# A change to a kernel

A Trainium2 kernel in raw Bass. Each change is traced through the code before it is run; then its result is given, and at the end why.

## The inputs

From the reference program:

~~~python
D_MODEL = 1024
BATCH = 1
SEQ = 256
DEPTH = 2
HEAD_DIM = 64
ROPE_THETA = 10000.0
RMS_EPS = 1e-6
N_BRANCH = 3
A_HEADS = 6
A_WIDTH = A_HEADS * HEAD_DIM
A_BLOCK = 256
A_TOPK = 3
A_QCHUNK = 32
B_HEADS = 6
B_WIDTH = B_HEADS * HEAD_DIM
B_KV_DIM = HEAD_DIM
B_TOPK = 256
B_IDX_HEADS = 4
B_IDX_DIM = HEAD_DIM
B_QCHUNK = 128
C_GROUPS = ((128, 1), (512, 4), (2048, 16))
C_SLOTS = 4
C_HEADS = C_SLOTS * len(C_GROUPS)
C_WIDTH = C_SLOTS * HEAD_DIM
C_BLOCK = 128
IN_SPLITS = (A_WIDTH, A_WIDTH, A_WIDTH, A_WIDTH,
             B_WIDTH, B_KV_DIM, B_KV_DIM, B_WIDTH, B_IDX_HEADS * B_IDX_DIM, B_IDX_DIM, B_IDX_HEADS,
             C_HEADS * HEAD_DIM, C_HEADS * HEAD_DIM, C_HEADS * HEAD_DIM, C_WIDTH,
             N_BRANCH * D_MODEL)
IN_WIDTH = sum(IN_SPLITS)
IN_OFFSETS = tuple(int(o) for o in np.cumsum(IN_SPLITS)[:-1])
CTX_LEN = 256
GRID_W = 64
N_MIXERS = 2
FFN_DIM = 2816
N_FOURIER_GROUPS = 4
FOURIER_GROUP_DIM = D_MODEL // N_FOURIER_GROUPS
N_MOD = 9
def setup_inputs(seed=0):
    out = dict(first_inputs(seed))
    for name, value in second_inputs(seed + 1).items():
        if name != "x":
            out[name + "_2"] = value
    return out
def setup_inputs(seed=0):
    import zlib
    import numpy as np
    out = dict(_drawn_inputs(seed))
    spreads = {}
    factors = {'norm_g': 3.55,
     'final_norm_g': 2.718,
     'ada_b_2': 3.807,
     'norm_g_2': 5.257,
     'final_g_2': 7.962,
     'four_b_2': 55.212}
    for name, (base, spread) in spreads.items():
        noise = np.random.default_rng([zlib.crc32(name.encode()), seed]).standard_normal(out[name].shape)
        drawn = base * np.exp(spread * noise) if base else spread * noise
        out[name] = jnp.asarray(drawn.astype(out[name].dtype))
    for name, factor in factors.items():
        out[name] = (out[name] * factor).astype(out[name].dtype)
    return out
~~~

## The kernel

This version passes the check below. Parts that the changes do not touch are left out, as marked.

~~~python
from contextlib import ExitStack, contextmanager
import numpy as np
import concourse.bass as bass
from concourse import mybir
F32 = mybir.dt.float32
F32R = mybir.dt.float32r
F16 = mybir.dt.float16
BF16 = mybir.dt.bfloat16
ACT = mybir.ActivationFunctionType
ALU = mybir.AluOpType
AX_X = mybir.AxisListType.X
P = 128
D = 1024
KT = D // P
T = 256
# ... lines 16 to 31 left out
LINE = 16
# ... lines 33 to 36 left out
WD = tuple((k * P, 0) for k in DOWN)
WD_LAST = tuple((k * P, LINE) for k in DOWN)
BINS = T + 1
EVEN, ODD = T // 2 + 1, T // 2 - 1
# ... lines 41 to 43 left out
UNSCALED = 2 * RING
RH = 4
RDV = 512
ADA = 9 * KT
HALF = KT // 2 * P
PAIRS = FT
CLASSIC = 2
NS = PAIRS - CLASSIC
# ... lines 52 to 65 left out
T_LOWS_BY_POOL = ((1, 0), (3, 0), (3, 1), (1, 1))
# ... lines 67 to 69 left out
QK, VN, GATE, MIXG, BR, OUT = 24, 12, 8, 24, 8, 8
# ... lines 71 to 73 left out
ADA_L = QK // 2
ADA_F = 40
ADA_H = LAYERS * ADA_L
# ... lines 77 to 79 left out
MASK = {("tri", 0): (0, 128), ("d4", 0): (128, 128), ("d16", 0): (256, 128),
# ... lines 81 to 136 left out
COLS = {}
# ... lines 138 to 153 left out
def turns(eng, count, *tallies):
    kept = [(t, t.base, t.n) for t, _ in tallies]
    with eng.Fori(0, count) as i:
# ... lines 157 to 162 left out
def program(nc, xT_d, cols_d, cond_d, ada_d, w1_d, wv_d, wu_d, wd_d, w2_d, rope_d, mask_d, ident_d, identb_d,
            dft_d, rope2_d, dist_d, mid_d, out_d):
    with ExitStack() as ctx:
# ... lines 166 to 235 left out
        y = a1("y", [P, TT, D])
        picked = a1("picked", [P, 3 * P], BF16)
        rope_rs = a1("rope_rs", [P, 2, T])
        ada = at("ada", [P, 2, D], F32, x_at + 4 * KT * T)
        ada_prod = at("ada_prod", [P, D], F32, sq_at)
# ... lines 241 to 269 left out
        mid_w = a3("mid_w", [P, D])
        mid_wh = a3("mid_w_high", [P, D], F32R)
        mid_wl = a3("mid_w_low", [P, D], F32R)
        middle = a3("middle", [P, 2 * EVEN])
        middle_hi = a3("middle_high", [P, 2 * EVEN], F32R)
        middle_lo = a3("middle_low", [P, 2 * EVEN], F32R)
# ... lines 276 to 285 left out
        fin = at("final", [P, TT, D], F32, h_at)
# ... lines 287 to 359 left out
        middle_copied = sem("middle_copied")
        mid_in = sem("mid_in")
        mid_high = sem("mid_high")
# ... lines 363 to 412 left out
        st_sum = sem("weight_sums_made")
# ... lines 414 to 472 left out
        def gated_tile(f):
            at_ = RDV * (f // 4) + T * (f % 2)
            return tuple(gated_both[:, 2 * part + f % 4 // 2, at_:at_ + T] for part in range(2))
# ... lines 476 to 488 left out
        def st_base(f):
            return 6 * NS * f
# ... lines 491 to 507 left out
        def _(e):
            xT = xT_d.rearrange("(k p) t -> p k t", p=P)
            e.dma_start(cols[:, :], cols_d).then_inc(cols_in, 16)
            def chunk(m, j, widths, src, row):
                e.wait_ge(lo_done, m + 1)
                at_ = sum(w for w, _ in widths[0:j]) if widths is WD else 0
                w = widths[j][0]
                e.dma_start(raw[:, j, 0:w], src[bass.ds(row, 1), :, at_:at_ + w].rearrange("a p n -> p (a n)"))\
                    .then_inc(landed[j], 16)
            def load(m0, n, widths, src, first):
                with e.Fori(0, n // RING) as i:
                    for j in range(RING):
                        chunk(m0 + RING * i + j, j, widths, src, first + (i if widths is WD else RING * i + j))
            def ada_row(r, slot):
                e.wait_ge(ada_done, r + 1)
                e.dma_start(ada[:, slot, :], ada_d[bass.ds(r, 1)].rearrange("a p n -> p (a n)"))\
                    .then_inc(ada_landed[slot], 16)
# ... lines 525 to 547 left out
            for L in range(LAYERS):
                m0, d0, _, _ = of_layer("qk", L)
                w0, r0 = per * L, ADA_L * L
# ... lines 551 to 554 left out
                            e.dma_start(x[:, 0, 2 * k:2 * k + 2, :], xT[:, 2 * k:2 * k + 2, 0:T]).then_inc(x_in[k], 16)
                if L:
                    e.wait_ge(ada_done, 2 + r0)
                e.dma_start(ada[:, :, :], cond_d).then_inc(cond_in, 16)
                if L == 0:
                    for dst, src in ((rope[:, :, :], rope_d.rearrange("p (a t) -> p a t", a=2)),
                                     (ident[:, :], ident_d), (identb[:, :], identb_d), (mask[:, :], mask_d)):
                        e.dma_start(dst, src).then_inc(consts_in, 16)
# ... lines 563 to 570 stand in the diff
                            e.wait_ge(c_silu, 2 * L + slot + 1)
                            ada_row(r0 + slot, slot)
                m1 = m0 + QK
# ... lines 574 to 581 stand in the diff
                load(m1 + VN, 2 * RING, W8, w1_d, w0 + QK)
                if L == LAYERS - 1:
                    e.wait_ge(ada_done, 2 + ADA_H)
                    e.dma_start(x[:, 1, :, :], xT[:, :, T:2 * T]).then_inc(context_in, 16)
                load(m1 + VN + 2 * RING, MIX + BR + OUT - 2 * RING, W8, w1_d, w0 + QK + 2 * RING)
            def unit(f, u, b, buffers):
                h = u // FFN_ROWS if isinstance(u, int) else 0
                e.wait_ge(ada2_done, UNIT_ROWS * f + u + 1)
# ... lines 590 to 592 left out
            def ffn(f):
# ... lines 594 to 596 left out
                if f == ADA_FFNS:
                    load(m1, 2 * NS, W8, wu_d, row0 + 2 * CLASSIC)
# ... lines 599 to 606 left out
                e.wait_ge(chunk_done, 1 + m0 + 2 * CLASSIC)
                for q in range(2):
                    unit(f, 2 + q, 2 + q, ada_up)
                def pair(n, par):
                    for j, ready, count in ((2 * par, lo_a12, NS * f + n - 1), (2 * par + 1, st_copy, 5 * (NS * f + n - 1))):
                        e.wait_ge(ready, count)
                        e.dma_start(raw[:, j, :], wu_d[bass.ds(row0 + 2 * CLASSIC + 2 * n + j % 2, 1), :, :]
                                    .rearrange("a p n -> p (a n)")).then_inc(landed[j], 16)
                    for q in range(2):
                        unit(f, 2 * n + q, 2 * par + q, ada_up)
                e.wait_ge(st_sum, 4 * NS * f + 4)
                with e.Fori(1, NS // 2) as i:
                    for par in range(2):
                        pair(2 * i + par, par)
                d0 = later[f"down{f}"][0]
                def down_load(o, j):
                    at_ = sum(w for w, _ in WD[0:j])
                    w = WD[j][0]
                    e.dma_start(raw[:, j, 0:w], wd_d[KT * f + o, :, at_:at_ + w]).then_inc(landed[j], 16)
                for j in range(RING):
                    p = NS * f + NS - 2 + j // 2
                    if j % 2 == 0:
                        e.wait_ge(lo_a12, p + 1)
# ... lines 630 to 646 left out
                                u += 1
                        if o + 2 < KT:
                            e.wait_ge(lo_done, d0 + RING * (o + 2) + j + 1)
                            down_load(o + 2, j)
            ffn(0)
            load(later["four"][0], RING, W8, w2_d, 0)
            e.wait_ge(chunk_done, 1 + later["down0"][0] + RING * KT - RING + 1)
            e.dma_start(dft[:, :, :], dft_d[:, 0:2 * BINS].rearrange("p (a t) -> p a t", a=2)).then_inc(tables_in, 16)
# ... lines 655 to 661 stand in the diff
            ffn(1)
            ffn(2)
            load(later["rq"][0], RING, W8, w2_d, KT)
            e.wait_ge(chunk_done, 1 + later["down2"][0] + RING * KT)
            e.dma_start(dist[:, :, :, :], dist_d.rearrange("p (a b t) -> p a b t", a=2, b=4)).then_inc(ret_tables_in, 16)
            e.dma_start(rope2[:, :, :], rope2_d.rearrange("p (a t) -> p a t", a=2)).then_inc(ret_tables_in, 16)
            load(later["rq"][0] + RING, 64 - RING, W8, w2_d, KT + RING)
            ffn(3)
            out_rows = out_d.rearrange("(a p) n -> p a n", p=P)
            for b in range(2):
                for tt, ready in ((0, rows_by_dve), (1, rows_by_act)):
                    part = slice(D // 2 * b, D // 2 * b + D // 2)
# ... lines 674 to 677 left out
        def _(e):
            n_sq, n_scaled, n_shifted = Tally(), Tally(), Tally()
            def split(lap, mm, c, width):
# ... lines 681 to 683 left out
                w, at_ = width
                e.activation(wh[:, c % RING, at_:at_ + w], raw[:, c % RING, 0:w], ACT.Copy).then_inc(hi_done, 1)
            def four_split(c):
                e.wait_ge(four_sum, c + 1)
                e.wait_ge(chunk_done, 1 + later["four"][0] + c - RING + 1)
                e.activation(wh[:, c % RING, 0:CW], four_sums(c), ACT.Copy).then_inc(hi_done, 1)
# ... lines 690 to 729 left out
            e.activation(spare[:, 5:6], eps[:, :], ACT.Copy).then_inc(emptied_a, 4)
            e.wait_ge(cols_in, 16)
            def plain_high(L, k):
                e.activation(hh[:, k, T:2 * T], xk(k, 1)[:, 0, :], ACT.Copy, scale=col("norm_g", L * KT + k))\
# ... lines 734 to 751 left out
            def std(bank):
                e.wait_ge(sq_summed, n_sq())
                e.activation(ps[:, bank, 0:T], ps[:, bank, 0:T], ACT.Sqrt, bias=eps[:, :], scale=1.0 / D)\
# ... lines 755 to 767 left out
            def turned_by_act(n):
# ... lines 769 to 771 left out
                e.activation(pq[:, b, tt, g, :], ps[:, n % 4, 0:BINS], ACT.Copy).then_inc(f1_by_act, 1)
# ... lines 773 to 801 left out
            for L in range(LAYERS):
# ... lines 803 to 805 left out
                def roots(k):
# ... lines 807 to 809 left out
                    e.activation(rs_token[:, :], ps[:, 6, 0:TT], ACT.Sqrt, bias=eps[:, :], scale=1.0 / D)
                    e.activation(ps[:, 7, 0:T], ps[:, 7, 0:T], ACT.Sqrt, bias=eps[:, :], scale=1.0 / D)\
# ... lines 812 to 828 left out
                for c in range(AHEAD, VN + AHEAD):
                    split(lap_of[0] + c // RING, m0 + c, c, WV[0] if c < VN else W8[0])
                    if 0 <= c - TILES_FROM < KT // 2:
                        for k in (2 * (c - TILES_FROM), 2 * (c - TILES_FROM) + 1):
                            e.wait_ge(scaled, n_scaled())
                            e.activation(hh[:, k, 0:T], ps[:, 6 + k % 2, 0:T], ACT.Copy).then_inc(norm_hi, 1)
# ... lines 835 to 865 left out
                for u in range(NU):
# ... lines 867 to 877 left out
                    e.activation(probT[u % 2][:, 0:w], ps[:, 3:5, :].rearrange("p a t -> p (a t)")[:, 0:w],
                                 ACT.Copy).then_inc(copied, 1)
# ... lines 880 to 885 left out
                e.activation(hh[:, f, T:2 * T], hn[:, YT_ORDER.index(f) % 2, 0:T], ACT.Copy).then_inc(norm_hi, 1)
                d0 = of_layer("br", L)[1]
                def merged_high(i, j):
                    e.wait_ge(emptied_d, 4 + d0 + RING * i + j + 1)
                    e.activation(flat(hh, RING * i + j, 0, T), hn[:, j % 2, 0:T], ACT.Copy).then_inc(norm_hi, 1)
                phase(laps("br"), W8, W8, merged_high)
                if L < LAYERS - 1:
                    d0 = of_layer("out", L)[1]
                    def next_high(k):
# ... lines 895 to 898 left out
                        e.activation(hh[:, k, T:2 * T], new, ACT.Copy, scale=col("norm_g", (L + 1) * KT + k))\
# ... lines 900 to 903 left out
                        e.activation(xk(k, 1)[:, 0, :], new, ACT.Copy).then_inc(x_copied, 1)
# ... lines 905 to 930 left out
            def up(f, all_split):
# ... lines 932 to 934 left out
                base, c0, p0 = st_base(f), 5 * NS * f, NS * f
                def lap(n):
                    return (m1 + 2 * n) // RING
                def high_of_raw(n, j, h, s, done):
                    e.wait_ge(landed[j], 16 * lap(n) + 16)
                    e.activation(half_slot(wh, s), raw_half(j, h), ACT.Copy).then_inc(done, 1)
# ... lines 941 to 944 left out
                def in_psum_and_high(c, at_c, source, s):
                    if not (isinstance(c, int) and c < 2):
                        e.wait_ge(lo_sum, c0 + c - 1)
                    e.activation(copy_bank(at_c), source, ACT.Copy)
                    e.activation(half_slot(wh, s), source, ACT.Copy).then_inc(st_copy, 1)
                def sum_high(n, par, which):
                    k = (2, 3, 1, 4).index(which)
                    e.wait_ge(st_sum, 4 * p0 + 4 * n + {3: 1, 1: 2, 2: 3, 4: 4}[which])
# ... lines 953 to 957 left out
                def t_highs(*which):
                    for i, part in which:
                        b = slice(2 * part, 2 * part + 2)
                        if i in (1, 3):
                            n = [x[0:2] for x in T_SUMS[f]].index((i, part))
                            e.wait_ge(t_summed_p, 4 * f + n + 1)
                            e.activation(th[i][:, b, :], t_sum[i][:, b, :], ACT.Copy).then_inc(t_high, 1)
                        else:
                            e.wait_ge(t_summed, 4 * f + T_LOWS_BY_DVE.index((i, part)) + 1)
                            e.activation(th[i][:, b, :], both(t_place(part, i), 2), ACT.Copy).then_inc(t_high, 1)
# ... lines 968 to 970 left out
                def keep_p1(par):
                    e.activation(p1s, ps[:, w_bank(par), 0:T], ACT.Copy).then_inc(p1_kept, 1)
                def keep_u2(n, par):
                    e.wait_ge(act_lat, 1 + p0 + n)
                    e.activation(u2s, ps[:, w_bank(par), 0:T], ACT.Copy).then_inc(u2_kept, 1)
                def keep_u4(par):
                    e.activation(u4s, ps[:, w_bank(par), 0:T], ACT.Copy).then_inc(u4_kept, 1)
# ... lines 978 to 985 left out
                def act_high(*tiles):
                    for t in tiles:
                        e.activation(ah[:, act_high_at(t), :], act[:, t, :], ACT.Copy).then_inc(tile_high, 1)
                def psum_and_high(*tiles):
                    for t in tiles:
                        k = LOW_BY_DVE.index(t)
                        if k < 2:
                            e.wait_ge(lo_sum, c0 + 5 * NS)
                        else:
                            e.wait_ge(tile_low_d, len(LOW_BY_DVE) * f + k - 1)
                        e.activation(copy_bank(k), act[:, t, :], ACT.Copy)
# ... lines 997 to 1061 left out
                with e.Fori(0, NS // 2 - 2) as i:
                    for par in (1, 0):
                        iteration(2 * i + 2 - par, par, True)
                iteration(NS - 3, 1, True, (0,))
                iteration(NS - 2, 0, False, (1,))
                def down_split(c):
                    e.wait_ge(landed[c], 16 * ((d0 + c) // RING) + 16)
                    w, at_ = WD[c]
                    e.activation(wh[:, c, at_:at_ + w], raw[:, c, 0:w], ACT.Copy).then_inc(hi_done, 1)
                n = NS - 1
                e.sem_inc(hi_done, 2 * NS)
                e.wait_ge(act_ctx, 1 + p0 + 4 - CLASSIC)
                e.wait_ge(st_copy, c0 + 5 * NS)
# ... lines 1075 to 1100 left out
                e.wait_ge(act_ctx, 1 + p0 + NS - 1)
                psum_and_high(20)
                e.wait_ge(act_ctx, 1 + p0 + NS)
# ... lines 1104 to 1129 left out
            def down(f, steps, after):
# ... lines 1131 to 1143 left out
                with e.Fori(1, n // RING - 2) as i:
# ... lines 1145 to 1172 left out
            up(0, n_split + 2 * KT)
            down(0, half_norms(0, 1, lambda k, q: flat(hf, k, T * q, T), normed, "four", WIDE, range(KT),
                               turned_between), WIDE)
            for n in (9, 11, 13, 15):
                turned_by_act(n)
            for n in range(8):
                b, g = divmod(n, 4)
# ... lines 1180 to 1192 stand in the diff
                e.wait_ge(emptied_d, 4 + later["four"][1] + o + 1)
                if o >= 2:
                    e.wait_ge(four_added, o - 1)
                e.activation(both(ps[:, 4 + o % 2, :], 2), xk(o, 2), ACT.Square).then_inc(four_squared, 1)
            shift = mod_shift(0, 6)
            def before_ffn1(k):
                if k == KT - 1:
# ... lines 1200 to 1241 left out
            def values_out(k):
# ... lines 1243 to 1248 left out
                for tt in range(2 * TT):
                    e.activation(vr[:, tt, RDV * g:RDV * g + RDV], ps[:, rv_bank(g) + tt, :], ACT.Copy, scale=-1.0 / RDV,
# ... lines 1251 to 1268 left out
            def head_high(h):
                for dv in range(4):
                    e.wait_ge(r_scaled, 4 * h + dv + 1)
                    e.activation(gated_tile(4 * h + dv)[0], yr[:, dv, :], ACT.Copy).then_inc(rhi, 1)
# ... lines 1273 to 1293 left out
            def mixed_tile(o):
                new = ps[:, ro_bank(o), 0:T]
                e.wait_ge(mixed_in, o + 1)
                e.activation(hh[:, o, 0:T], new, ACT.Copy, scale=gain[:, 5, o:o + 1, 0]).then_inc(norm_hi, 1)
# ... lines 1298 to 1300 left out
                e.activation(xk(o, 1)[:, 0, :], new, ACT.Copy).then_inc(mixed_copied, 1)
# ... lines 1302 to 1311 left out
            def gained(o):
                e.wait_ge(emptied_d, 4 + d0 + RING * o + RING)
                e.activation(xg[:, o, :], xk(o, 1)[:, 0, :], ACT.Copy, scale=col("final_g_2", o)).then_inc(x_gained, 1)
# ... lines 1315 to 1324 left out
            e.activation(rs[:, 0:TT], ps[:, 6:8, 0:1].rearrange("p a b -> p (a b)"), ACT.Sqrt, bias=eps[:, :],
                         scale=1.0 / D).then_inc(std_done, 1)
            e.wait_ge(root_inverse, 1)
            for b in range(2):
                e.wait_ge(x_turned, KT // 2 * b + KT // 2)
                e.activation(fin[:, 1, D // 2 * b:D // 2 * b + D // 2], ps[:, 4 + b, :], ACT.Copy, scale=rs[:, 1:2])\
                    .then_inc(rows_by_act, 1)
        @block.gpsimd
        def _(e):
# ... lines 1334 to 1342 left out
            def split(mm, c, width):
                e.wait_ge(hi_done, mm + 1)
                w, at_ = width
                e.tensor_tensor(wl[:, c % RING, at_:at_ + w], raw[:, c % RING, 0:w],
                                wh[:, c % RING, at_:at_ + w].bitcast(F32), ALU.subtract).then_inc(lo_done, 1)
# ... lines 1348 to 1367 left out
            for L in range(LAYERS):
# ... lines 1369 to 1372 left out
                def gated_low(f):
                    n = YT_ORDER.index(f)
                    e.wait_ge(norm_hi, n_nhi())
                    e.tensor_tensor(hl[:, f, T:2 * T], hn[:, n % 2, 0:T], hh[:, f, T:2 * T].bitcast(F32),
                                    ALU.subtract).then_inc(norm_split, 1)
# ... lines 1378 to 1401 left out
                def merged_low(i, j):
                    e.wait_ge(norm_hi, n_nhi())
                    e.tensor_tensor(flat(hl, RING * i + j, 0, T), hn[:, j % 2, 0:T],
                                    flat(hh, RING * i + j, 0, T).bitcast(F32), ALU.subtract)\
# ... lines 1406 to 1409 left out
            def strassen_up(f):
                m0 = later[f"up{f}"][0]
                m1, d0 = m0 + 2 * CLASSIC, later[f"down{f}"][0]
                p0 = NS * f
                def added(which, in0, in1, op):
                    e.tensor_tensor(sums[:, which - 1, :], in0, in1, op).then_inc(st_sum, 1)
                def low(s, j, h, done):
                    e.tensor_tensor(half_slot(wl, s), raw_half(j, h), half_slot(wh, s).bitcast(F32), ALU.subtract)\
# ... lines 1418 to 1421 left out
                def sum3(n, par):
# ... lines 1423 to 1425 left out
                    added(3, raw_half(2 * par, 0), raw_half(2 * par + 1, 0), ALU.subtract)
# ... lines 1427 to 1429 left out
                def sum2(n, par):
                    e.wait_ge(st_sum, 4 * (p0 + n) + 2)
                    added(2, sums[:, 0, :], raw_half(2 * par, 0), ALU.subtract)
                def sum4(n, par):
                    sum_free(n, 3)
                    e.wait_ge(st_sum, 4 * (p0 + n) + 3)
                    added(4, raw_half(2 * par, 1), sums[:, 1, :], ALU.subtract)
                def low_a11(n, par):
                    e.wait_ge(st_a11, p0 + n + 1)
                    low(AT_A11, 2 * par, 0, lo_a11)
                def low_a12(n, par):
                    e.wait_ge(st_a12, p0 + n + 1)
                    low(AT_A12, 2 * par, 1, lo_a12)
                def pair(n, par):
                    sum3(n, par)
                    sum1(n, par)
                    sum2(n, par)
                    low_a11(n, par)
                    sum4(n, par)
                    low_a12(n, par)
                def token_sum(i, part, ready):
                    k1, k2 = slice(2 * part, 2 * part + 2), slice(4 + 2 * part, 6 + 2 * part)
# ... lines 1452 to 1454 left out
                    e.tensor_tensor(t_sum[i][:, k1, :], in0, in1, ALU.subtract).then_inc(t_summed_p, 1)
                def token_low(i, part):
                    b = slice(2 * part, 2 * part + 2)
                    e.wait_ge(t_high, 8 * f + T_HIGHS.index((i, part)) + 1)
                    if i == 1:
                        e.wait_ge(t_summed, 4 * f + part + 1)
                    e.tensor_tensor(tl[i][:, b, :], t_sum[i][:, b, :], th[i][:, b, :].bitcast(F32), ALU.subtract)\
                        .then_inc(t_split_p, 1)
                split(m0 + AHEAD, AHEAD, WIDE[AHEAD])
                sum3(0, 0)
                sum1(0, 0)
                sum2(0, 0)
# ... lines 1467 to 1483 stand in the diff
                def tile_lows(*tiles):
                    for t in tiles:
                        e.wait_ge(tile_high, FT * f + t + 1)
                        e.tensor_tensor(al[:, t, :], act[:, t, :], ah[:, act_high_at(t), :].bitcast(F32), ALU.subtract)\
                            .then_inc(tile_low_p, 1)
                tile_lows(0, 1, 2, 3, 4, 6)
                e.sem_inc(lo_done, 2 * NS)
# ... lines 1491 to 1496 left out
            def ffn(f, halves, up, down, after):
                def act_low(i, j):
# ... lines 1499 to 1501 left out
                    e.tensor_tensor(flat(al, 2 * i + j // 2, 0, halves * T), hn[:, j // 2, 0:halves * T],
                                    flat(ah, 2 * i + j // 2, 0, halves * T).bitcast(F32), ALU.subtract)\
# ... lines 1504 to 1515 left out
            def four_weights(c):
# ... lines 1517 to 1522 left out
                e.tensor_tensor(both_halves[:, HALF:CW], raw_half(j, 0), raw_half(j, 1), ALU.subtract).then_inc(four_sum, 1)
            def four_low(c):
                e.wait_ge(hi_done, later["four"][0] + c + 1)
                e.tensor_tensor(wl[:, c % RING, 0:CW], four_sums(c), wh[:, c % RING, 0:CW].bitcast(F32), ALU.subtract)\
                    .then_inc(lo_done, 1)
            ffn(0, 2, WIDE, WD, WIDE)
            for c0 in (0, RING):
                for c in range(c0, c0 + RING):
# ... lines 1531 to 1544 stand in the diff
            ffn(1, 2, WIDE, WD, W8)
            ffn(2, 2, WIDE, WD, W8)
            phase(later["rq"], W8, WIDE)
            phase(later["rk"], WIDE, WIDE)
            phase(later["rv"], WIDE, W8)
            def head_low(h):
                for dv in range(4):
                    f = 4 * h + dv
                    high, low = gated_tile(f)
                    e.wait_ge(rhi, f + 1)
                    e.tensor_tensor(low, yr[:, dv, :], high.bitcast(F32), ALU.subtract).then_inc(rgn, 1)
# ... lines 1556 to 1565 left out
        def _(e):
# ... lines 1567 to 1580 left out
            def plain_low(L, k):
                e.wait_ge(norm_hi, 4 * KT * L + k + 1)
                e.scalar_tensor_tensor(out=hl[:, k, T:2 * T], in0=xk(k, 1)[:, 0, :], scalar=col("norm_g", L * KT + k),
                                       in1=hh[:, k, T:2 * T].bitcast(F32), op0=ALU.mult, op1=ALU.subtract)\
# ... lines 1585 to 1591 left out
            def first_low(c):
                e.wait_ge(hi_done, c + 1)
                e.wait_ge(lo_done, RING + c)
                here = slice(LINE, LINE + CW)
                e.tensor_tensor(wl[:, c, here], raw[:, c, :], wh[:, c, here].bitcast(F32), ALU.subtract)\
# ... lines 1597 to 1610 left out
            def rotate(bank, table, out1, out2, ready, count):
                pair = ps[:, bank:bank + 2, 0:T]
                cs, sn = (table[:, r:r + 1, :].broadcast_to([P, 2, T]) for r in range(2))
                e.tensor_tensor(both(tn[:, 0, :], 2), pair, cs, ALU.mult).then_inc(dve_step, 1)
                e.tensor_tensor(pair, pair, sn, ALU.mult).then_inc(dve_step, 1)
                own(2)
                e.tensor_tensor(out1, tn[:, 0, 0:T], ps[:, bank + 1, 0:T], ALU.subtract).then_inc(dve_step, 1)
# ... lines 1618 to 1644 left out
            def finish_row(l, row):
                r0, b0 = ADA * l + KT * row, COLS["ada_b"][0] + ADA * l + KT * row
                jn, kind = divmod(row, 3)
                for q in range(2):
                    e.tensor_tensor(mod[:, r0:r0 + KT, q], mod[:, r0:r0 + KT, q], cols[:, b0:b0 + KT], ALU.add)\
# ... lines 1650 to 1655 left out
                for q in range(2):
                    if kind == 1:
                        e.scalar_tensor_tensor(out=gain[:, 3 * l + jn, :, q], scalar=1.0, in0=mod[:, r0:r0 + KT, q],
                                               in1=cols[:, k0:k0 + KT], op0=ALU.add, op1=ALU.mult)\
                            .then_inc(dve_step, 1)
                    else:
                        e.tensor_scalar(gate[:, 3 * l + jn, :, q], mod[:, r0:r0 + KT, q],
# ... lines 1663 to 1678 left out
            def low_tile(k, q, shift_of):
                slot = SCALED_AT + n_high.n % 2
                e.wait_ge(norm_hi, n_hi0[0] + n_high() - n_high0[0])
                e.scalar_tensor_tensor(out=hl[:, k, T * q:T * q + T], in0=ps[:, slot, 0:T], scalar=shift_of(k, q),
                                       in1=hh[:, k, T * q:T * q + T].bitcast(F32), op0=ALU.add, op1=ALU.subtract)\
# ... lines 1684 to 1714 left out
            for L in range(LAYERS):
# ... lines 1716 to 1727 left out
                def modulate_pair(i, j):
                    modulate(ADA_L * L + 2 * i + j // 2, ADA_L // 2 * L + i, j // 2)
# ... lines 1730 to 1749 left out
                def normed_low(k):
                    e.wait_ge(norm_hi, h0 + k + 1)
                    e.tensor_tensor(hl[:, k, 0:T], ps[:, 6 + k % 2, 0:T], hh[:, k, 0:T].bitcast(F32), ALU.subtract)\
# ... lines 1753 to 1902 left out
                for k in range(OUT):
# ... lines 1904 to 1909 left out
                    e.scalar_tensor_tensor(out=hl[:, k, T:2 * T], in0=new, scalar=col("norm_g", (L + 1) * KT + k),
                                           in1=hh[:, k, T:2 * T].bitcast(F32), op0=ALU.mult, op1=ALU.subtract)\
# ... lines 1912 to 1939 left out
            e.tensor_scalar(tn[:, 0, 0:T], sums[:, 0:T], EPS / D, EPS * EPS, ALU.mult, ALU.add).then_inc(dve_step, 1)
            own(1)
            e.scalar_tensor_tensor(out=sums[:, T:2 * T], in0=sums[:, T:2 * T], scalar=1.0 / D, in1=tn[:, 0, 0:T],
# ... lines 1943 to 1949 left out
            def up(f):
                m0, d0, _, _ = later[f"up{f}"]
                m1 = m0 + 2 * CLASSIC
                base, c0, p0 = st_base(f), 5 * NS * f, NS * f
                def token_sum(i, part):
                    k1, k2 = slice(2 * part, 2 * part + 2), slice(4 + 2 * part, 6 + 2 * part)
# ... lines 1956 to 1964 left out
                    e.tensor_tensor(both(t_place(part, i), 2), in0, in1, ALU.subtract).then_inc(t_summed, 1)
                def token_low(i, part):
                    b = slice(2 * part, 2 * part + 2)
                    e.wait_ge(t_high, 8 * f + T_HIGHS.index((i, part)) + 1)
                    e.tensor_tensor(tl[i][:, b, :], both(t_place(part, i), 2), th[i][:, b, :].bitcast(F32), ALU.subtract)\
                        .then_inc(t_split, 1)
# ... lines 1971 to 1973 left out
                def low(c, at_c, s):
                    e.wait_ge(st_copy, c0 + c + 1)
                    e.tensor_tensor(half_slot(wl, s), copy_bank(at_c), half_slot(wh, s).bitcast(F32), ALU.subtract)\
                        .then_inc(lo_sum, 1)
                def low_s2(n, par):
                    low(5 * n, 5 * par, AT_S2)
                def low_s3(n, par):
                    low(5 * n + 1, 5 * par + 1, AT_S3)
                def low_s1(n, par):
                    low(5 * n + 2, 5 * par + 2, AT_S1)
                def low_s4(n, par):
                    low(5 * n + 3, 5 * par + 3, AT_S4)
                def low_a22(n, par):
                    low(5 * n + 4, 5 * par + 4, AT_A22)
# ... lines 1988 to 2013 left out
                def tile_lows(tiles):
                    for t in tiles:
                        e.wait_ge(tile_high, FT * f + t + 1)
                        e.tensor_tensor(al[:, t, :], copy_bank(LOW_BY_DVE.index(t)), ah[:, act_high_at(t), :].bitcast(F32),
                                        ALU.subtract).then_inc(tile_low_d, 1)
# ... lines 2019 to 2035 left out
                token_low(2, 0)
                token_low(2, 1)
                classic(0)
                token_low(4, 0)
                token_low(4, 1)
# ... lines 2041 to 2054 left out
                with e.Fori(0, NS // 2 - 1) as i:
# ... lines 2056 to 2059 left out
                n = NS - 1
                finish_pair(n - 1, 0)
                e.wait_ge(act_ctx, 1 + p0 + n)
                e.sem_inc(emptied_d, 2 * NS - RING)
                low_s4(n, 1)
                low_a22(n, 1)
                half_row(n, 1, NS // 2 - 1, 0)
                c22(n)
                half_row(n, 1, NS // 2 - 1, 1)
# ... lines 2069 to 2175 left out
            for n in range(8):
                b, g = divmod(n, 4)
                e.wait_ge(f2_high, 2 * n + 2)
                for (lo, w), to in zip(F2_PARTS, four_places(b)):
                    e.tensor_tensor(four_lo[:, g, to:to + w], ps[:, 4 + (n + (n >= 4)) % 4, lo:lo + w],
                                    four_hi[:, g, to:to + w].bitcast(F32), ALU.subtract).then_inc(f2_split, 1)
            e.tensor_scalar(minus_gate[:, :, :], gate[:, 1, :, :], -1.0, None, ALU.mult).then_inc(dve_step, 1)
            own(1)
            def four_out(o, bank, qs):
                rising, falling = slice(0, EVEN), slice(EVEN, T)
# ... lines 2186 to 2324 left out
            e.tensor_tensor(hl[:, :, T:T + 2], shift6, hh[:, :, T:T + 2].bitcast(F32), ALU.subtract)\
                .then_inc(shift_split, 1)
            for o in range(KT):
# ... lines 2328 to 2333 left out
                e.scalar_tensor_tensor(out=hl[:, o, 0:T], in0=new, scalar=gain[:, 5, o:o + 1, 0],
                                       in1=hh[:, o, 0:T].bitcast(F32), op0=ALU.mult, op1=ALU.subtract)\
# ... lines 2336 to 2374 left out
            def last_low(k):
                e.wait_ge(last_high, k + 1)
                e.scalar_tensor_tensor(out=last_h[1][:, k, :], in0=ps[:, 6 + k % 2, 0:T], scalar=mod_shift(1, 6)(k, 0),
                                       in1=last_h[0][:, k, :].bitcast(F32), op0=ALU.add, op1=ALU.subtract)\
# ... lines 2379 to 2409 left out
            for b in range(2):
                e.wait_ge(x_turned, KT // 2 * b + KT // 2)
                e.tensor_scalar(fin[:, 0, D // 2 * b:D // 2 * b + D // 2], ps[:, 2 + b, :], rs[:, 0:1], None, ALU.mult)\
                    .then_inc(rows_by_dve, 1)
        @block.tensor
        def _(e):
# ... lines 2416 to 2422 left out
            def products(bank, j, tiles, k0, move, lo, n, first, last, ready=None, to=0, line=None):
# ... lines 2424 to 2426 left out
                for t in tiles:
                    w = slice(t * P + line, t * P + line + P)
# ... lines 2429 to 2431 left out
                    hi, low = mh[:, k, lo:lo + n], ml[:, k, lo:lo + n]
                    e.matmul(ps[:, bank, to:to + n], wh[:, j, w], hi, start=(first and t == tiles[0]), stop=False)
                    e.matmul(ps[:, bank, to:to + n], wh[:, j, w], low, start=False, stop=False)
                    end = e.matmul(ps[:, bank, to:to + n], wl[:, j, w], hi, start=False,
# ... lines 2436 to 2438 left out
            def one(bank, j, t, k, lo, n, first, last, line, to=None):
                w = slice(t * P + line, t * P + line + P)
                to = lo if to is None else to
                out, hi, low = ps[:, bank, to:to + n], hh[:, k, lo:lo + n], hl[:, k, lo:lo + n]
                e.matmul(out, wh[:, j, w], hi, start=first, stop=False)
                e.matmul(out, wh[:, j, w], low, start=False, stop=False)
                return e.matmul(out, wl[:, j, w], hi, start=False, stop=last)
# ... lines 2446 to 2456 left out
            def plain(base, cols_n, freed, lo=0, ready=None, banks=range(RING)):
                m0, d0, a0, n = base
                e.sem_inc(passed, 1)
                with e.Fori(0, n // RING) as i:
# ... lines 2461 to 2466 left out
            def natural(j, c, width, bank, tts, first, last, at_=0):
                for tt in range(tts):
                    for t in range(2):
                        tok = slice(at_ + P * tt, at_ + P * tt + P)
                        w = slice(t * width, t * width + width)
# ... lines 2472 to 2479 left out
            for L in range(LAYERS):
# ... lines 2481 to 2495 left out
                with e.Fori(0, n // RING - 1) as i:
# ... lines 2497 to 2519 left out
                for g in range(VG):
                    if g == 2:
                        e.wait_ge(ada_done, 2 + ADA_L * (L + 1))
# ... lines 2523 to 2538 left out
                def score_pair(u):
# ... lines 2540 to 2564 left out
                    else:
                        assert (even[0], odd[0]) == (1, 0)
                        at_ = MASK["w128", 1][0]
                        e.matmul(ps[:, 0, :], identb[:, :], mask[:, at_:at_ + 512], start=True, stop=False)
                        e.matmul(ps[:, 1, 0:2 * P], identb[:, :], mask[:, at_ + 512:at_ + 768], start=True, stop=False)
# ... lines 2570 to 2630 left out
                with e.Fori(0, n // RING) as i:
# ... lines 2632 to 2683 left out
            def up(f, begun=3):
# ... lines 2685 to 2689 left out
                p0, c0 = NS * f, 5 * NS * f
                def half(bank, s, move, k0, lo, first):
                    mh, ml = move
                    out = ps[:, bank, 0:T]
                    for t in range(KT // 2):
                        at_ = LINE + HALF * (s % 2) + P * t
                        high, low = wh[:, s // 2, at_:at_ + P], wl[:, s // 2, at_:at_ + P]
                        hi, lo_ = mh[:, k0 + t, lo:lo + T], ml[:, k0 + t, lo:lo + T]
                        e.matmul(out, high, hi, start=(first and t == 0), stop=False, skip_group_check=not first)
                        e.matmul(out, high, lo_, start=False, stop=False, skip_group_check=not first)
                        end = e.matmul(out, low, hi, start=False, stop=(t == KT // 2 - 1), skip_group_check=not first)
# ... lines 2701 to 2748 left out
                with e.Fori(0, NS // 2 - 1) as i:
                    for par in (1, 0):
                        iteration(2 * i + 2 - par, par)
                n = NS - 1
# ... lines 2753 to 2758 left out
            def down_loop(f, w, pairs):
                m0, d0, a0, n = later[f"down{f}"]
                e.wait_ge(emptied_d, 4 + d0 - 2)
                with e.Fori(0, pairs) as i:
# ... lines 2763 to 2765 left out
            def down_chunk(f, m0, d0, c0, j, bank, lo, w, line=0):
# ... lines 2767 to 2773 left out
                for t in range(DOWN[j]):
# ... lines 2775 to 2780 left out
                    here = slice(t * P + line, t * P + line + P)
                    hi, low = ah[:, act_high_at(k), lo:lo + w], al[:, k, lo:lo + w]
                    e.matmul(out, wh[:, j, here], hi, start=(k == 0), stop=False)
                    e.matmul(out, wh[:, j, here], low, start=False, stop=False)
                    end = e.matmul(out, wl[:, j, here], hi, start=False, stop=(k == FT - 1))
                return end
            def down(f):
# ... lines 2788 to 2791 left out
                with e.Fori(1, KT // 2 - 1) as i:
# ... lines 2793 to 2845 left out
                    end = e.matmul(ps[:, n % 4, 0:BINS], hf[:, 2 * g + kk, tok:tok + P], dft[:, kk, :], start=(kk == 0),
                                   stop=(kk == 1))
                end.then_inc(f1_done, 1)
            def turned_ready(n):
                e.wait_ge(f1_by_dve, sum(m <= n for m in TURNED_BY_DVE))
                e.wait_ge(f1_by_act, sum(m <= n for m in TURNED_BY_ACT))
            turned_ready(7)
            for u, (b, g) in enumerate(((0, 0), (0, 1), (0, 2), (0, 3), (None, None), (1, 0), (1, 1), (1, 2), (1, 3))):
# ... lines 2854 to 2860 stand in the diff
                if b is None:
                    for b in range(2):
                        for tt in range(TT):
                            end = e.matmul(bank[0:4, T * b:T * b + EVEN], pq[:, b, tt, :, T], dftn[:, tt, 0, 0:EVEN],
                                           start=(tt == 0), stop=(tt == TT - 1))
                else:
                    for part, lo, n in ((0, 0, EVEN), (1, EVEN, T // 2)):
                        for tt in range(TT):
# ... lines 2869 to 2871 left out
            def even_sums(bank, o, bs, ready=False):
                j, at_ = o % RING, (0, EVEN - 1)[bs[0]]
                n = 2 * EVEN if len(bs) == 2 else EVEN + 1
                to = ps[:, bank, 0:n]
                for g in range(4):
                    if ready:
                        e.wait_ge(f2_split, 8 + 2 * g + 2)
                    w = slice(g * P, g * P + P)
                    hi, low = (t[:, g, at_:at_ + n] for t in (four_hi, four_lo))
                    e.matmul(to, wh[:, j, w], hi, start=(g == 0), stop=False)
                    e.matmul(to, wh[:, j, w], low, start=False, stop=False)
# ... lines 2883 to 2892 stand in the diff
                to = ps[:, bank, lo:lo + n]
                for g in range(4):
                    w = slice(HALF + g * P, HALF + g * P + P)
                    hi, low = (t[:, g, at_:at_ + n] for t in (four_hi, four_lo))
                    e.matmul(to, wh[:, j, w], hi, start=(g == 0), stop=False)
                    e.matmul(to, wh[:, j, w], low, start=False, stop=False)
                    end = e.matmul(to, wl[:, j, w], hi, start=False, stop=(g == 3))
                return end
# ... lines 2901 to 3014 left out
            def gated_products(j, fs, ready=False, bank=6):
                for f in fs:
                    if ready:
                        e.wait_ge(rgn, f + 1)
                    w = slice(f % KT * P + LINE, f % KT * P + LINE + P)
# ... lines 3020 to 3041 left out
            with e.Fori(0, n // RING - 2) as i:
# ... lines 3043 to 3067 left out
            at_ = UNSCALED + RING
            with e.Fori(0, (n - at_) // RING) as i:
                for j in range(RING):
                    e.wait_ge(lo_done, RING + m0 + at_ + RING * i + j + 1)
                    e.wait_ge(emptied_d, d0 + at_ + RING * i + j - j % 2 + 2)
# ... lines 3073 to 3101 left out
def tables():
    f32 = np.float32
# ... lines 3104 to 3106 left out
    rope = np.concatenate([np.tile(cos, (4, 1)), np.tile(sin, (4, 1))], 1).astype(f32)
# ... lines 3108 to 3111 left out
    mask = np.zeros((P, MASKW), f32)
# ... lines 3113 to 3117 left out
    bins = np.concatenate([c[:, 0:P], 0 * s[:, 0:1], s[:, 1:P], c[:, P:P + 1]], 1)
    by_feature = bins.reshape(2, P, BINS).transpose(1, 0, 2).reshape(P, -1)
    by_token = (np.stack([c, -s], 1) / T).reshape(TT, P, 2, T).transpose(1, 0, 2, 3).reshape(P, -1)
    dft = np.concatenate([by_feature, by_token], 1).astype(f32)
# ... lines 3122 to 3125 left out
    ang2 = np.concatenate([row[:, None] * inv2, col[:, None] * inv2], 1).astype(f32)
    rope2 = np.concatenate([np.cos(ang2).T, np.sin(ang2).T], 1).astype(f32)
    j, q = np.arange(T)[:, None], np.arange(T)[None, :]
    fwd = np.concatenate([np.maximum(q - j, 0), q - j + T], 0).astype(f32)
    bwd = np.concatenate([np.maximum(j - q, 0), T - q + j], 0).astype(f32)
# ... lines 3131 to 3134 left out
def kernel(x, norm_g, w_in, w_br_a, w_br_b, w_br_c, w_out, final_norm_g, c_2, ctx_2, c_ctx_2, ada_w_2, ada_b_2,
           norm_g_2, final_g_2, ffn_w_gate_2, ffn_w_up_2, ffn_w_down_2, four_w_2, four_b_2, ret_w_in_2,
# ... lines 3137 to 3141 left out
    xT = np.concatenate([x[0].transpose(1, 0), ctx_2[0].transpose(1, 0)], 1)
    decay = np.broadcast_to(ret_decay_2.reshape(1, 8), (P, 8))
    cond = np.broadcast_to(np.stack([c_2[0], c_ctx_2])[None], (P, 2, D))
    cols = np.concatenate([rows(norm_g), rows(final_norm_g), rows(norm_g_2), rows(final_g_2),
                           rows(ada_b_2), decay], 1)
    ada = np.concatenate([w.transpose(1, 0).reshape(ADA, P, D) for w in ada_w_2], 0)
# ... lines 3148 to 3161 left out
    for l in range(LAYERS):
        branch = np.concatenate([w_br_a[l], w_br_b[l], w_br_c[l]], 0)
        w1 += [tiles(w_in[l][:, qk_cols]), tiles(w_in[l][:, g_cols]), tiles(branch), tiles(w_out[l])]
        padded = np.concatenate([w_in[l][:, v_cols[0]], np.zeros((D, 4), np.float32), w_in[l][:, v_cols[1]]], 1)
        wv.append(natural_chunks(padded, VW))
    w1, wv = np.concatenate(w1, 0), np.concatenate(wv, 0)
    wu, wd = [], []
    for l in range(LAYERS):
        for f in range(2):
            both = np.stack([tiles(ffn_w_gate_2[l, f]), tiles(ffn_w_up_2[l, f])], 1)
            wu.append(both.reshape(2 * FT, P, CW))
            wd.append(tiles(ffn_w_down_2[l, f]))
    wu, wd = np.concatenate(wu, 0), np.concatenate(wd, 0)
    ret = ret_w_in_2[0]
    ro = tiles(ret_w_out_2[0]).reshape(KT, P, 2, CW).transpose(0, 2, 1, 3).reshape(2 * KT, P, CW)
    mirrored = [P] + list(range(T - 1, P, -1))
# ... lines 3178 to 3184 stand in the diff
    given = [("xT", xT), ("cols", cols), ("cond", cond), ("ada", ada), ("w1", w1), ("wv", wv), ("wu", wu), ("wd", wd), ("w2", w2),
             ("rope", rope), ("mask", mask.astype(ml_dtypes.bfloat16)), ("ident", np.eye(P, dtype=np.float32)),
             ("identb", np.eye(P, dtype=ml_dtypes.bfloat16)), ("dft", dft), ("rope2", rope2), ("dist", dist),
             ("mid", mid)]
    nc = _bacc.Bacc("TRN2", target_bir_lowering=False, num_devices=1)
    arrays, args = {}, []
    for name, a in given:
        a = np.ascontiguousarray(a)
        arrays[f"in_{name}_dram"] = a
        args.append(nc.dram_tensor(f"in_{name}_dram", a.shape, _mybir.dt.from_np(a.dtype), kind="ExternalInput").ap())
    args.append(nc.dram_tensor("out_0_dram", (T, D), F32, kind="ExternalOutput").ap())
    program(nc, *args)
    r = _run(nc, [arrays], core_ids=[0])
    return r.results[0]["out_0_dram"].reshape(1, T, D)
~~~

## The check

Each version is built for the chip and then run in the instruction-level simulator with its race detector on. The run must end, and the outputs must be finite and agree with the reference within bounds. A version can fail by a data race, a semaphore race, a deadlock, NaN or inf, wrong values, a read of memory that it has not written, or a refusal by the build. The simulator fills memory that was never written with NaN and refuses most reads of bytes that still belong to an earlier tile.

## Change 1, to the kernel above

~~~diff
--- before.py
+++ after.py
@@ -563,8 +563,10 @@
                 for i in range(1, QK // RING):
                     for j in range(RING):
                         chunk(m0 + RING * i + j, j, W8, w1_d, w0 + RING * i + j)
-                        if j % 2 and i > 1:
-                            ada_row(r0 + 2 * (i - 1) + j // 2, j // 2)
+                        if j == 2 and i > 1:
+                            ada_row(r0 + 2 * (i - 1), 0)
+                        if j == 0 and i > 2:
+                            ada_row(r0 + 2 * (i - 2) + 1, 1)
                         heads_behind(d0, RING * i + j)
                     if i == 1:
                         for slot in range(2):
@@ -574,8 +576,12 @@
                 for i in range(VN // RING):
                     for j in range(RING):
                         chunk(m1 + RING * i + j, j, WV, wv_d, VN * L + RING * i + j)
-                        if i == 0 and j % 2:
-                            ada_row(r0 + ADA_L - 2 + j // 2, j // 2)
+                        if (i, j) == (0, 0):
+                            ada_row(r0 + ADA_L - 3, 1)
+                        if (i, j) == (0, 2):
+                            ada_row(r0 + ADA_L - 2, 0)
+                        if (i, j) == (1, 0):
+                            ada_row(r0 + ADA_L - 1, 1)
                         heads_behind(d0, QK + RING * i + j)
                 for c in range(QK + VN, QK + VN + 3):
                     heads_behind(d0, c)
@@ -655,7 +661,7 @@
             e.dma_start(dftn[:, :, :, :], dft_d[:, 2 * BINS:2 * BINS + 4 * T].rearrange("p (a b t) -> p a b t", a=TT, b=2))\
                 .then_inc(tables_in, 16)
             e.wait_ge(chunk_done, 1 + later["down0"][0] + RING * KT)
-            e.dma_start(mid_w[0:5, :], mid_d).then_inc(mid_in, 16)
+            e.dma_start(mid_w[:, :], mid_d).then_inc(mid_in, 16)
             for c in range(RING, KT):
                 e.wait_ge(four_sum, c - RING + 1)
                 e.dma_start(raw[:, c % RING, 0:CW], w2_d[c]).then_inc(landed[c % RING], 16)
@@ -1180,13 +1186,13 @@
                 e.wait_ge(f2_done, n + 1 + (n >= 4))
                 if n == 3:
                     e.wait_ge(mid_in, 16)
-                    e.activation(mid_wh[0:5, :], mid_w[0:5, :], ACT.Copy).then_inc(mid_high, 1)
+                    e.activation(mid_wh[:, :], mid_w[:, :], ACT.Copy).then_inc(mid_high, 1)
                 if n == 4:
-                    e.wait_ge(middle_copied, 1)
+                    e.wait_ge(middle_copied, 2)
                     e.activation(both(middle[0:4, :], 2), both(ps[0:4, 4, :], 2)[:, :, 0:EVEN], ACT.Copy)\
                         .then_inc(middle_copied, 1)
-                    e.wait_ge(middle_copied, 2)
-                    e.activation(middle_hi[0:5, :], middle[0:5, :], ACT.Copy).then_inc(mid_high, 1)
+                    e.wait_ge(middle_copied, 3)
+                    e.activation(middle_hi[:, :], middle[:, :], ACT.Copy).then_inc(mid_high, 1)
                 for (lo, w), to in zip(F2_PARTS, four_places(b)):
                     e.activation(four_hi[:, g, to:to + w], ps[:, 4 + (n + (n >= 4)) % 4, lo:lo + w], ACT.Copy)                        .then_inc(f2_high, 1)
             def four_square(o):
@@ -1467,17 +1473,16 @@
                 for i, part, ready in T_SUMS[f]:
                     token_sum(i, part, ready)
                 low_a11(0, 0)
-                token_low(*T_LOWS_BY_POOL[0])
                 low_a12(0, 0)
-                for i, part in T_LOWS_BY_POOL[1:]:
+                for i, part in T_LOWS_BY_POOL:
                     token_low(i, part)
                 sum4(0, 0)
                 sum3(1, 1)
                 low_a11(1, 1)
                 sum1(1, 1)
                 sum2(1, 1)
+                low_a12(1, 1)
                 sum4(1, 1)
-                low_a12(1, 1)
                 with e.Fori(1, NS // 2) as i:
                     for par in range(2):
                         pair(2 * i + par, par)
@@ -1531,14 +1536,16 @@
                     four_weights(c)
                 if c0:
                     e.wait_ge(mid_high, 1)
-                    e.tensor_tensor(mid_wl[0:5, :], mid_w[0:5, :], mid_wh[0:5, :].bitcast(F32), ALU.subtract)\
+                    e.tensor_tensor(mid_wl[:, :], mid_w[:, :], mid_wh[:, :].bitcast(F32), ALU.subtract)\
                         .then_inc(mid_split, 1)
                     e.wait_ge(mid_high, 2)
-                    e.tensor_tensor(middle_lo[0:5, :], middle[0:5, :], middle_hi[0:5, :].bitcast(F32), ALU.subtract)\
+                    e.tensor_tensor(middle_lo[:, :], middle[:, :], middle_hi[:, :].bitcast(F32), ALU.subtract)\
                         .then_inc(mid_split, 1)
                 for c in range(c0, c0 + RING):
                     four_low(c)
                 if c0 == 0:
+                    e.memset(middle[:, :], 0.0).then_inc(middle_copied, 1)
+                    e.wait_ge(middle_copied, 1)
                     e.memset(middle[0:5, :], 1.0).then_inc(middle_copied, 1)
             for c in range(AHEAD):
                 split(later["up1"][0] + c, c, W8[0])
@@ -2854,7 +2861,7 @@
                 if u == 4:
                     turned_ready(15)
                 if u == 8:
-                    e.wait_ge(middle_copied, 2)
+                    e.wait_ge(middle_copied, 3)
                 elif u >= 4:
                     e.wait_ge(f2_split, 2 * u - 6)
                 bank = ps[:, 4 + u % 4, :]
@@ -2883,10 +2890,10 @@
                     e.matmul(to, wl[:, j, w], hi, start=False, stop=False)
                 if o == 0:
                     e.wait_ge(mid_split, 2)
-                w, hi, low = slice(P * o, P * o + P), middle_hi[0:5, at_:at_ + n], middle_lo[0:5, at_:at_ + n]
-                e.matmul(to, mid_wh[0:5, w], hi, start=False, stop=False)
-                e.matmul(to, mid_wh[0:5, w], low, start=False, stop=False)
-                return e.matmul(to, mid_wl[0:5, w], hi, start=False, stop=True)
+                w, hi, low = slice(P * o, P * o + P), middle_hi[:, at_:at_ + n], middle_lo[:, at_:at_ + n]
+                e.matmul(to, mid_wh[:, w], hi, start=False, stop=False)
+                e.matmul(to, mid_wh[:, w], low, start=False, stop=False)
+                return e.matmul(to, mid_wl[:, w], hi, start=False, stop=True)
             def odd_sums(bank, o, bs):
                 j, at_ = o % RING, 2 * EVEN + (0, ODD - 1)[bs[0]]
                 n, lo = (2 * ODD, 2 * EVEN) if len(bs) == 2 else (ODD + 1, EVEN + 1)
@@ -3178,7 +3185,7 @@
     four_rows = [T * g + f for half in (list(range(P)), mirrored) for g in range(D // T) for f in half]
     four = four_w_2[0][four_rows].copy()
     four[D // 2::P] = 0.0
-    mid = np.concatenate([four_w_2[0][P::T], four_b_2[0:1]], 0)
+    mid = np.concatenate([four_w_2[0][P::T], four_b_2[0:1], np.zeros((P - 5, D), np.float32)], 0)
     w2 = np.concatenate([tiles(four), tiles(ret[:, 0:D]), tiles(ret[:, D:2 * D]),
                          natural_chunks(ret[:, 2 * D:4 * D], RDV), tiles(ret[:, 4 * D:6 * D]), ro], 0)
     rope, mask, dft, rope2, dist = tables()
~~~

### Trace

1. The hunks, in the diff's order.
 - Sync queue, query/key loads: `ada_row` moves from j = 1 and 3 to j = 2, and for odd rows to j = 0 of the next lap. It touches `ada` slots 0/1, `ada_done`, `ada_landed`.
 - Sync queue, value loads: rows `ADA_L - 3`, `- 2`, `- 1` at (0,0), (0,2), (1,0).
 - Sync queue: `mid_w[:, :]` is loaded instead of five partitions.
 - ScalarE: `mid_wh` and `middle_hi` on all partitions; `middle_copied` waits become 2 and 3.
 - GpSimd, `strassen_up`: `low_a12(0, 0)` goes before every `token_low`; `low_a12(1, 1)` goes before `sum4(1, 1)`. It touches `raw`, `sums`, `wl`, `lo_a12`, `st_sum`.
 - GpSimd, Fourier: full-height lows and one more memset of `middle`.
 - TensorE: `middle_copied` 3, and K = 128 instead of 5 in `even_sums`.
 - Host: `mid` gains 123 zero rows.

2. Ada rows, numbers. The `raw` ring has four slots (`2 * par + 1` reaches 3 and the loops use `range(RING)`), QK = 24, ADA_L = 12. For i = 1, rows 0 and 1 load as before. i = 2: row 2, slot 0. i = 3: row 3 slot 1 at j = 0, row 4 slot 0 at j = 2. i = 4: 5, 6. i = 5: 7, 8. Values: row 9 slot 1 at (0,0), row 10 slot 0 at (0,2), row 11 slot 1 at (1,0). Every row 0 to 11 appears once, in rising order, with parity matching its slot. `e.wait_ge(ada_done, r + 1)` still guards each slot.

3. Does the later load of odd rows close a cycle? Row 2i+1 now follows chunk (i+2, 0), which waits for `lo_done` of chunk (i+1, 0). That split needs its ring slot used by chunk (i, 0). `modulate_pair(i, j)` consumes row 2i+1 with j = 2, so chunk (i, 0) does not by itself depend on it. TensorE's `e.wait_ge(ada_done, 2 + ADA_L * (L + 1))` stands at g == 2; row 11 goes out after value chunk 4, which needs only the low split of value chunk 0. `heads_behind` also sits between, and its waits are left out. The printed lines show no cycle.

4. Middle data. Host `mid` has rows 4 + 1 + 123 = 128 by 1024, matching `mid_w` [P, D]. Who writes `middle` rows 5 to 127? `e.memset(middle[:, :], 0.0)` does, incrementing `middle_copied` to 1; GpSimd waits for 1, then writes rows 0:5 with 1.0 and brings it to 2. ScalarE waits for 2, writes rows 0:4 from PSUM (3), waits for 3, then copies all rows. TensorE reuses the bank at u = 8 only after 3. Increments are ordered 1, 2, 3, so no wait can be met by another one.

5. Full-height products: rows 5 to 127 hold 0 in `mid_wh`, `mid_wl`, `middle_hi` and `middle_lo`, adding 0. `mid_split` 2 still precedes the matmuls. The tensors were already declared with P partitions, so no space changes. The widened regions are written at the same points as the five-row ones. This hunk closes.

6. GpSimd first pair: `low_a12(0, 0)` waits for `st_a12` p0 + 1 and increments `lo_a12` before `sum4(0, 0)`. In the old order `low_a12(0, 0)` also preceded `sum4(0, 0)`. `sum4` reads `raw_half(2 * par, 1)`, here raw slot 0. What keeps sync from refilling slot 0 before that read? The sync queue prints `e.wait_ge(st_sum, 4 * NS * f + 4)` before its pair loop, and the fourth sum of pair 0 is `sum4(0, 0)`. Slot 0 is covered.

7. GpSimd second pair. Old order: `sum4(1, 1)` then `low_a12(1, 1)`. New order: `low_a12(1, 1)` then `sum4(1, 1)`. `sum4(1, 1)` is `added(4, raw_half(2 * par, 1), sums[:, 1, :], ALU.subtract)`, so it reads the second half of raw slot 2 and brings `st_sum` to 4*p0 + 8. Which wait guards refilling slot 2? Sync `pair(n, par)` uses `(2 * par, lo_a12, NS * f + n - 1)`. For i = 1, par = 1, n = 3: slot 2 waits for `lo_a12` >= NS*f + 2, which is reached when `low_a12(0, 0)` and `low_a12(1, 1)` have completed. Under the new order that says nothing about `sum4(1, 1)`, which comes after.

8. Is it closed by something earlier on the sync queue? Before it stand: `st_sum` >= 4*NS*f + 4 (pair 0 only); pair n = 2, with `lo_a12` >= NS*f + 1 for slot 0 and `st_copy` >= 5*(NS*f + 1) for slot 1, again pair 0's five copies; then `unit` waits on `ada2_done` for units 4 and 5, on adaptation rows recycling older buffers. The count `st_copy` >= 5*(NS*f + 2), which would imply S4 of pair 1 was copied and so `sum4(1, 1)` made, guards slot 3 and stands after the slot 2 DMA has been issued. The hidden part of `unit` concerns the ada buffers; the printed lines show nothing there tied to pair 1's fourth sum.

9. Middle and last trips of the loop: `pair(n, par)` on GpSimd still runs `sum4(n, par)` before `low_a12(n, par)`, so `lo_a12` there covers the sum. Only n = 1 is broken, once per `strassen_up(f)`. Consequence at n = 3: the sync DMA writes `raw[:, 2, :]` from `wu_d` while GpSimd may still be reading `raw_half(2, 1)`. The Trainium skill's DMA page says any semaphore wait happens on the issuing engine before dispatch, and no printed wait ahead of this refill covers `sum4(1, 1)`, so nothing printed orders this pair of accesses.

10. Could `low_a12(1, 1)` before `sum4(1, 1)` hang instead? It would need ScalarE to make S4 of pair 1 before the A12 high of pair 1. That order is in left-out lines; no printed line shows it. `low_a12(0, 0)` before the token lows likewise waits only for a ScalarE copy.

11. Weighing: the ada rows and the middle data close on the printed lines. The `lo_a12` signal for pair 1 no longer follows the last GpSimd read of raw slot 2, and the refill for pair 3 relies on that signal alone. The race detector should report an unordered DMA write against a GpSimd read in SBUF, in the first Strassen up phase. A hang from the hidden ScalarE order or from `heads_behind` is the lesser alternative.

Verdict before the run: it fails with a data race (chance of passing: 10 in 100).

### Result

The version failed with a data race.

~~~text
RaceCondition: Single-core race (core 0)
WRITE(raw_53) without proper synchronization with prior op READ(raw_53) which is Pool instruction #250, but this WRITE is only synchronized with Pool instructions through #249. The current op is SDMA packets on HWDGE queue of SP (qSPDynamicHW) engines 0,1,2,3,4,5,6,7,8,9,10,11,12,13,14,15 (#325 on engine 0).
Prior Instruction I-6211 :  PL TensorTensor wait:S[weight_sums_made]>=7 out=[dt.float32@weight_sums_112_set+1536:[[2048, 128], [1, 512]]] in=[dt.float32@raw_53_set+2560:[[4096, 128], [1, 512]], dt.float32@weight_sums_112_set+512:[[2048, 128], [1, 512]]] op=AluOpType.subtract  update:S[weight_sums_made]++1
Current Instruction I-807 :  SP DMACopy out=[dt.float32@raw_53_set+2048:[[4096, 128], [1, 1024]], R64[SP_bcreg0_lo:SP_bcreg0_hi]] in=[dt.float32@in_wu_dram_set:R[SP_tmp_805][[1024, 128], [1, 1024]], R64[SP_bcreg0_lo:SP_bcreg0_hi]] queue=qSPDynamicHW mode=Copy oob_is_err=True cce_op=AluOpType.bypass single_packet=False ant_dge_precooked=True  update:S[landed2]+=16
~~~

## Trying a fix

Step 7 found it. The READ at `raw_53_set+2560`, waiting for `weight_sums_made` >= 7, is `sum4(1, 1)` in `strassen_up(0)`; the WRITE at `+2048` with `landed2` is the slot 2 refill of sync `pair(3, 1)`. The `lo_a12` increment must again follow that read.

~~~diff
--- before.py
+++ after.py
@@ -1482,6 +1482,6 @@
                 sum1(1, 1)
                 sum2(1, 1)
+                sum4(1, 1)
                 low_a12(1, 1)
-                sum4(1, 1)
                 with e.Fori(1, NS // 2) as i:
                     for par in range(2):
~~~

With `sum4(1, 1)` before `low_a12(1, 1)`, `lo_a12` >= 2 covers both reads of slot 2, as `pair` already does for later n. No count changes, and every `strassen_up(f)` is mended together. The early `low_a12(0, 0)` stays and is covered by `st_sum`. The full-height middle data runs later and was not reached by the failed run; its printed counts agree, so it is only a small risk. Chance of passing: 88 in 100.

The patched version passed the check.

The run confirms that the restored order closes the race and that no second fault follows in the simulator; it was not run on a chip. This cures the fault but gives up the early `low_a12(1, 1)`. A sync wait for pair 1's fourth sum before the slot 2 refill is another place. "both reads of slot 2" is too few: `sum3`, `sum2` and `low_a11` read it too.

## Why change 1 failed

The rule: a buffer may be refilled only after every earlier read of its bytes, and the Trainium skill's page "DMA: Bandwidth & Descriptors" gives a semaphore wait by the issuing engine as the way to order a DMA. Before the change, pair 1's `low_a12` followed its fourth sum, so one count stood for both. On a chip the refill could overwrite the half while or before Pool reads it, giving wrong sums; how often is not run.

The trace in hindsight. Step 7 decided it, with step 8 showing that no earlier wait covers pair 1's fourth sum: count 8 was missing, only 4 was awaited.

Step 8 left part of `unit` unseen, and steps 3 and 10 rested on left-out waits (`heads_behind`, the ScalarE order). The patched version keeps the ada rows, the full-height middle data and the early `low_a12(0, 0)`, so it settles in the simulator that together these neither hang nor spoil values. The failed run answers step 10's doubt about the early `low_a12(1, 1)` for `strassen_up(0)`: the refill had passed its wait for `lo_a12` >= 2, and Pool had reached `sum4(1, 1)`, so that order did not hang there.

To carry over. When two instructions on one engine swap places, list every wait on the semaphore of the one that moves earlier. Check whether such a wait also stood for the other's read or write of a buffer, in the peeled first trips as well as in the loop.
